# A change to a kernel

A Trainium2 kernel in raw Bass. Each change is traced through the code before it is run; then its result is given, and at the end why.

## The inputs

From the reference program:

~~~python
D_MODEL = 1024
BATCH = 1
SEQ = 256
DEPTH = 1
CHUNK = 64
EPS = 1e-6
D_CONV = D_MODEL
CONV_K = 31
SSM_EXPAND = 2
D_INNER = SSM_EXPAND * D_MODEL
SSM_HEADDIM = 64
SSM_HEADS = D_INNER // SSM_HEADDIM
SSM_GROUPS = 4
SSM_HPG = SSM_HEADS // SSM_GROUPS
SSM_STATE = 128
SSM_CONV_K = 4
N_BRANCHES = 2
IN_GLU = 2 * D_CONV
IN_Z = D_INNER
IN_XBC = D_INNER + 2 * SSM_GROUPS * SSM_STATE
IN_DT = SSM_HEADS
IN_GATE = N_BRANCHES * D_MODEL
D_IN_PROJ = IN_GLU + IN_Z + IN_XBC + IN_DT + IN_GATE
MOE_GROUPS = 8
MOE_EXPERTS_PER_GROUP = 8
N_EXPERTS = MOE_GROUPS * MOE_EXPERTS_PER_GROUP
MOE_TOP_K = 2
D_FF_EXPERT = D_MODEL // 2
MOE_BLOCK = 128
DEPTH_2 = 2
MLA_HEADS = 8
MLA_NOPE = 64
MLA_ROPE = 32
MLA_QK = MLA_NOPE + MLA_ROPE
MLA_V = 64
MLA_Q_RANK = 384
MLA_KV_RANK = 256
ROPE_BASE = 10000.0
Q_BLOCK = 128
GLA_HEADS = 4
GLA_DK = 64
GLA_DV = 128
GLA_GATE_RANK = 16
GLA_TAU = 16.0
GLA_CHUNK = 64
S5_CH = 512
S5_GROUP = 16
S5_GROUPS = S5_CH // S5_GROUP
S5_STATE = 64
def setup_inputs(seed=0):
    out = dict(first_inputs(seed))
    for name, value in second_inputs(seed + 1).items():
        if name != "x":
            out[name + "_2"] = value
    return out
def setup_inputs(seed=0):
    import zlib
    import numpy as np
    out = dict(_drawn_inputs(seed))
    spreads = {}
    factors = {'norm1_g': 7.474,
     'cv_dw_b': 8.0,
     'cv_ln_g': 8.0,
     'cv_ln_b': 8.0,
     'ssm_conv_b': 8.0,
     'd_skip': 99.575,
     'ssm_norm_g': 8.0,
     'b_grp': 8.0,
     'b_er': 7.026,
     'norm1_g_2': 2.864,
     'mla_q_norm_g_2': 8.0,
     'mla_kv_norm_g_2': 8.0,
     'mla_q_head_g_2': 8.0,
     'mla_k_head_g_2': 8.0,
     'gla_b_gate_2': 2.951,
     'gla_out_g_2': 5.898,
     's5_lam_re_2': 64.0,
     's5_lam_im_2': 16.573,
     's5_b_re_2': 31.744,
     's5_b_im_2': 31.768,
     's5_c_re_2': 32.36,
     's5_c_im_2': 32.544,
     's5_log_dt_2': 21.202,
     's5_b_glu_2': 58.622,
     'gate_b_2': 8.0,
     'norm2_g_2': 4.143}
    for name, (base, spread) in spreads.items():
        noise = np.random.default_rng([zlib.crc32(name.encode()), seed]).standard_normal(out[name].shape)
        drawn = base * np.exp(spread * noise) if base else spread * noise
        out[name] = jnp.asarray(drawn.astype(out[name].dtype))
    for name, factor in factors.items():
        out[name] = (out[name] * factor).astype(out[name].dtype)
    return out
~~~

## The kernel

This version passes the check below. Parts that the changes do not touch are left out, as marked.

~~~python
from contextlib import ExitStack
import numpy as np
import concourse.bass as bass
from concourse import mybir
F32 = mybir.dt.float32
I32 = mybir.dt.int32
U32 = mybir.dt.uint32
F32R = mybir.dt.float32r
ALU = mybir.AluOpType
ACT = mybir.ActivationFunctionType
AX = mybir.AxisListType
D = 1024
# ... lines 13 to 16 left out
NEAR = 8
NMORE = NBLK - NEAR
BLKROWS = 32
TAPS = 5
NEXP = 64
EPS = 1e-6
ROUND = 12582912.0
TWO_PI = 6.283185307179586
C1 = 6.28125
C2 = 1.93500518798828125e-3
C3 = 3.0199159819e-7
PAR = [("c", 8), ("bada", 48), ("n1g", 8), ("cw", 248), ("cb", 8), ("lng", 8), ("lnb", 8), ("sw", 96), ("sb", 24),
       ("dtb", 1), ("alog", 1), ("dsk", 16), ("sng", 16), ("n2g", 8), ("fg", 8)]
for _l in range(2):
    PAR += [(f"{_n}{_l}", _w) for _n, _w in (
        ("n1g", 8), ("qng", 3), ("kvg", 2), ("glab", 2), ("gog", 1), ("lre", 16), ("lim", 16), ("ldt", 16),
        ("s5d", 4), ("s5bg", 4), ("gateb", 24), ("n2g", 8))]
CONST = [("ident", 128), ("ones", 128), ("amask", 128), ("lmask", 128), ("before", 128), ("iota", 256), ("upto", 64),
         ("kthr", 8), ("shift", 1), ("m64", 64), ("first", 2), ("id32", 32), ("cos", 32), ("sin", 32), ("index", 1)]
ROWS = [("brt", 72), ("qhg0", 96), ("khg0", 96), ("qhg1", 96), ("khg1", 96)]
def offsets(table):
    at, out = 0, {}
    for name, width in table:
        out[name] = (at, width)
        at += width
    return out, at
# ... lines 43 to 48 stand in the diff
    "mm_pt": ("mm_x", 24), "mm_spread": ("mm_rt", 2), "ginv": ("tail", 24), "mm_q": ("x_turned", 8),
    "cut_high": ("fallen", 32), "cut_low": ("pos", 2), "gate_high": ("nt", 4), "gate_low": ("table", 2), "oc_high": ("logits", 1), "oc_low": ("dst", 2),
    "mid_mean": ("neg", 2), "mid_inverse": ("dv", 2), "out_half": ("group_sum", 2), "demodulated": ("asg", 2), "ff_high": ("high", 16), "ff_low": ("low", 16), "mm_ff": ("mm_tail", 24),
    "angle": ("ada_row", 12), "eb": ("exp", 32), "exped": ("ln1p", 1), "gate_ln": ("n1", 8), "nh": ("silu_c", 1), "w_high": ("silu_c", 9), "gelu": ("silu_c", 23), "glu": ("sg", 8),
    "groot": ("uc_high", 8), "gsq": ("xa", 24), "head_root": ("xt", 24), "mg_high": ("yc_high", 8), "n_high": ("z_high", 8), "hid_high": ("zg", 32),
    "at": ("centred", 8), "bc": ("col", 1), "branch": ("conv", 24), "fraction": ("dt", 1), "gate_in": ("gt", 4),
    "gqk": ("mod", 12), "h_mid": ("mu", 1), "h_out": ("n1_scaled", 8), "uc_sum": ("pads", 2), "head_sum": ("pads", 3), "expert_end0": ("par", 16), "expert_end1": ("x", 16), "expert_end2": ("const", 16), "hid_low": ("rest", 1), "hid_sq": ("taps", 8), "hid_sum": ("cs_parts", 1),
    "inner": ("ut", 8), "ket": ("uc_low", 8), "latent": ("uc_unit", 8), "mg": ("weighed", 32), "mg_low": ("xdt", 8), "n_low": ("y", 16),
    "n_mid": ("yc", 8), "neg_max": ("yc_low", 8), "oa": ("yz", 16), "ob": ("z_low", 8), "oc": ("zn", 16), "nl": ("eps", 2), "w_low": ("eps", 10), "outer": ("eps", 24),
}
class Line:
    def __init__(self, e, sem):
        self.e, self.sem, self.count, self.last = e, sem, {}, None
    def after(self, *results):
        for r in results:
            self.e.wait_ge(*r)
        if not results and self.last is not None:
            self.e.wait_ge(*self.last)
            self.last = None
        return self.e
    def done(self, ins, sem=None):
        sem = self.sem if sem is None else sem
        n = self.count[sem.name] = self.count.get(sem.name, 0) + 1
        ins.then_inc(sem, 1)
        self.last = (sem, n)
        return self.last
class Ring:
    def __init__(self, e, banks, named, emptied):
        self.e, self.banks, self.open, self.named, self.emptied = e, list(banks), set(), named, emptied
    def take(self, name):
        b = next(b for b in self.banks if b not in self.open)
        self.banks.remove(b)
        self.banks.append(b)
        self.open.add(b)
        self.named[name] = b
        if b in self.emptied:
            self.e.wait_ge(*self.emptied.pop(b))
# ... lines 86 to 89 left out
class Kernel:
    def __init__(self, nc, ctx, a, out):
# ... lines 92 to 100 left out
        self.par_t, self.const_t, self.rows_t = self.sb("par", [128, pn]), self.sb("const", [128, cn]), self.sb("rows", [128, rn])
        self.par = lambda name: self.par_t[:, po[name][0]:po[name][0] + po[name][1]]
# ... lines 103 to 110 left out
            self.ar = first.enter_context(nc.sbuf_tensor("ar", [128, 93, 256], F32))
# ... lines 112 to 121 left out
    def s(self, name):
        name = AFTER[name][0] if name in AFTER else name
        if name not in self.sems:
            self.sems[name] = self.ctx.enter_context(self.nc.semaphore(f"s_{name}"))
        return self.sems[name]
    def at(self, name, n):
        return self.s(name), AFTER[name][1] + n if name in AFTER else n
# ... lines 129 to 170 left out
    at = ADDED[name]
# ... lines 172 to 177 left out
    at, sums = ADDED[name], k.tiles(89, 1)[:, 0, :]
# ... lines 179 to 191 left out
        before = m - 2 if (m - 2) % 4 else m - 3
# ... lines 193 to 204 left out
def root(k, o, r, end, width):
# ... lines 206 to 209 left out
    o.done(o.after().activation(k.tiles(87, 1)[:, 0, :], k.pb[SUMS][:, 0:T], ACT.Sqrt, scale=1.0 / width, bias=k.eps), k.s("root"))
# ... lines 211 to 229 left out
def mixer_loads():
# ... lines 231 to 235 left out
    for p in range(PAIRS + 1):
        for _ in range(fills_at(p)):
            if n % 4 == 0:
                out.append(("f", n // 4))
            n += 1
        if ada_at(p):
            out.append(("ada", 4 + p // 2))
# ... lines 243 to 254 left out
def mixer_slot(k, e, what, i, shape):
    n = LOADS.index((what, i))
    e.wait_ge(*k.at(f"slot{n % 4}", 16 * (n // 4 + 1)))
    return k.slot(n % 4, shape)
def mixer_sp(k, e):
    a, w_in = k.a, k.a["w_in"]
    e.dma_start(k.par_t[:, :], a["par"]).then_inc(k.s("par"), 16)
# ... lines 262 to 281 left out
class Mix:
    def __init__(self, k):
# ... lines 284 to 291 left out
        self.cs, self.dt, self.ex = sm[:, 0, :], sm[:, 1, :], sm[:, 2, :]
# ... lines 293 to 312 left out
def split_parts(k, j):
    i = LOADS.index(SPLIT[j]) % 4
    low, high = (k.raw[:, i, :] if i < 2 else k.parts[:, i - 2, :]), k.parts[:, 2 + j % 2, :]
    return k.slot(i, [128, 8, 512]), low.rearrange("p (k n) -> p k n", k=8), high.rearrange("p (k n) -> p k n", k=8)
def split_high(k, o, j, half):
    raw, low, high = split_parts(k, j)
    n = LOADS.index(SPLIT[j])
# ... lines 320 to 349 left out
def mixer_pe(k, e, emptied):
# ... lines 351 to 364 left out
    def projection(what, blk, i):
# ... lines 366 to 372 left out
        if (what, blk) not in SPLIT:
            return product(name, mixer_slot(k, e, what, blk, [128, 8, 512]) if i == 0 else k.slot(LOADS.index((what, blk)) % 4, [128, 8, 512]), 128 * i)
        j = SPLIT.index((what, blk))
# ... lines 376 to 405 left out
    def filler():
# ... lines 407 to 412 left out
        else:
            w = k.slot(LOADS.index(("f", n // 4)) % 4, [128, 8, 512])
# ... lines 415 to 421 left out
    for i, x in enumerate((m_.dt[0:32, 0:128], m_.dt[0:32, 128:256], m_.cs[0:32, 0:128], m_.cs[0:32, 128:256], m_.rest)):
# ... lines 423 to 439 left out
    def spread(p):
        b = ring.take(("cs", p))
# ... lines 442 to 534 left out
def mixer_ac(k, e, o):
    m_ = Mix(k)
    n1, uc, xa, z, g = m_.n1, m_.uc, m_.xa, m_.z, m_.g
    e.wait_ge(*k.at("par", 16))
    e.wait_ge(*k.at("eps", 2))
    o.done(o.after().activation(k.sc, k.par("c"), ACT.Silu), k.s("silu_c"))
# ... lines 541 to 551 left out
    for i in range(8):
        e.wait_ge(*k.at("n1_scaled", i + 1))
        o.done(e.activation(n1[:, i, :], n1[:, i, :], ACT.Identity, bias=k.mod[:, i:i + 1]), k.s("n1"))
# ... lines 555 to 560 left out
    for blk in range(2):
# ... lines 562 to 564 left out
        for i in range(4):
# ... lines 566 to 568 left out
            o.done(e.activation(m_.sg[:, i, :], k.pb[k.bank["b", 4 * blk + i]][:, 0:T], ACT.Sigmoid), k.s("sg"))
    for half in range(2):
        split_high(k, o, 3, half)
    sw = k.par("sw").rearrange("p (m j) -> p m j", j=4)
    for m in range(24):
# ... lines 574 to 580 left out
        acc = k.pb[k.bank["x", m]][:, 0:T]
        o.done(e.activation(m_.xt[:, m % 3, 3:259], acc, ACT.Copy))
        o.done(e.activation(xa[:, m, :], acc, ACT.Identity, scale=sw[:, m, 3:4], bias=k.par("sb")[:, m:m + 1]), k.s("xt"))
# ... lines 584 to 588 left out
    o.done(o.after().activation(m_.ex, m_.ex, ACT.Exp, scale=-1.0))
    o.done(o.after().activation(m_.ea, k.par("alog"), ACT.Exp))
    o.done(o.after().activation(m_.ex, m_.ex, ACT.Ln, bias=1.0), k.s("ln1p"))
    fills = [0]
    def filler():
# ... lines 594 to 598 left out
        acc = k.pb[k.bank["f", n]][:, 0:T]
        if n < 16:
            o.done(e.activation(z[:, n, :], acc, ACT.Silu), k.s("zg"))
        else:
            o.done(e.activation(g[:, n - 16, :], acc, ACT.Sigmoid), k.s("zg"))
# ... lines 604 to 606 left out
    def decay(h):
        lbuf, bc = m_.lb[h % 6], k.pb[k.bank["cs", h // 2]][:, 256 * (h % 2):256 * (h % 2) + 256]
# ... lines 609 to 612 left out
        o.done(e.activation(lbuf[:, 0:128], bc[:, 0:128], ACT.Relu, scale=-1.0, bias=c0))
        o.done(e.activation(lbuf[:, 128:256], bc[:, 128:256], ACT.Relu, scale=-1.0, bias=cr))
        o.done(e.activation(lbuf[:, 256:384], bc[:, 128:256], ACT.Relu, scale=-1.0, bias=c1), k.s("fallen"))
# ... lines 616 to 657 left out
    for m in range(8):
        e.wait_ge(*k.at("uc_unit", m + 1))
        o.done(e.activation(uc[:, m, :], uc[:, m, :], ACT.Silu, scale=k.par("lng")[:, m:m + 1], bias=k.par("lnb")[:, m:m + 1]))
# ... lines 661 to 700 left out
def mixer_ve(k, e, o):
    m_ = Mix(k)
    n1, uc, xa, z, g, ut, xt = m_.n1, m_.uc, m_.xa, m_.z, m_.g, m_.ut, m_.xt
    cs, dt, ex, rest, col = m_.cs, m_.dt, m_.ex, m_.rest, m_.col
# ... lines 705 to 709 left out
    def ada_add(blk):
        e.wait_ge(*k.at("ada_columns", blk + 1))
        c0 = 4 * blk
        o.done(o.after().tensor_tensor(k.mod[:, c0:c0 + 4], k.pb[k.bank["mod", blk]][:, 0:4], k.par("bada")[:, c0:c0 + 4], ALU.add), k.s("mod"))
    e.wait_ge(*k.at("par", 16))
    for blk in range(4):
        ada_add(blk)
    o.done(o.after().scalar_tensor_tensor(m_.g1, k.mod[:, 8:16], 1.0, k.par("n1g"), ALU.add, ALU.mult))
# ... lines 718 to 727 left out
    cw = k.par("cw").rearrange("p (m j) -> p m j", j=31)
    taps, ready, made = [0], [0], {}
    def run_taps(n):
        for _ in range(min(n, ready[0] - taps[0])):
# ... lines 732 to 735 left out
            if j == 0:
                made[m] = o.done(e.tensor_scalar(uc[:, m, :], ut[:, m, 0:T], cw[:, m, 0:1], k.par("cb")[:, m:m + 1], ALU.mult, ALU.add))
# ... lines 738 to 755 left out
    sw = k.par("sw").rearrange("p (m j) -> p m j", j=4)
# ... lines 757 to 774 left out
    o.done(o.after().tensor_scalar(dt, k.pb[k.bank["dt", 0]][:, 0:T], k.par("dtb"), None, ALU.add), k.s("dt"))
# ... lines 776 to 778 left out
    for i in range(2):
        s = slice(128 * i, 128 * i + 128)
        o.done(o.after().tensor_tensor_scan(cs[:, s], k.con("ones"), ex[:, s], 0.0, ALU.mult, ALU.add))
    o.done(o.after().tensor_scalar(rest, cs[0:32, 0:128], -1.0, cs[0:32, 127:128], ALU.mult, ALU.add), k.s("rest"))
    o.done(e.memset(m_.pick_head[64:128, :].bitcast(F32), 0.0))
    o.done(e.tensor_copy(m_.pick_head[0:64, :], k.con("id32")[0:64, :]))
    t = o.done(e.tensor_copy(m_.cs_parts, cs))
    o.done(o.after(t).tensor_tensor(m_.cs_parts[32:64, :], cs[32:64, :], m_.cs_parts[32:64, :].bitcast(F32), ALU.subtract), k.s("cs_parts"))
# ... lines 787 to 806 left out
    def gather(m):
        e.wait_ge(*k.at("mixed", 2 * m + 2))
        t = o.done(e.scalar_tensor_tensor(xa[:, m, :], xa[:, m, :], k.par("dsk")[:, m:m + 1], k.pb[k.bank["y", m]][:, 0:T], ALU.mult, ALU.add), k.s("y"))
# ... lines 810 to 812 left out
    def norm(grp):
# ... lines 814 to 817 left out
        for i in range(4):
            m = 4 * grp + i
            o.done(e.scalar_tensor_tensor(z[:, m, :], z[:, m, :], k.par("sng")[:, m:m + 1], inv, ALU.mult, ALU.mult), k.s("zn"))
# ... lines 821 to 875 left out
    for j in range(8):
        if j == 6:
            yc_low(7)
            o.done(e.scalar_tensor_tensor(g2, k.mod[:, 32:40], 1.0, k.par("n2g"), ALU.add, ALU.mult))
# ... lines 880 to 887 left out
        for n in range(TAIL_GROUPS[j - 1] if j else 0, TAIL_GROUPS[j]):
            acc = k.pb[k.bank["tail", n]][:, 0:T]
            e.wait_ge(*k.at("mm_tail", n + 1))
            m = n % 8
            if n < 8:
                o.done(e.tensor_tensor(m_.yc[:, m, :], acc, g[:, 8 + m, :], ALU.mult), k.s("tail"))
            elif n < 16:
                t = o.done(e.tensor_tensor(m_.tmp[:, m % 2, :], acc, g[:, m, :], ALU.mult), k.s("tail"))
# ... lines 896 to 898 left out
            else:
                t = o.done(e.scalar_tensor_tensor(k.h[:, m, :], acc, k.mod[:, 16 + m:17 + m], k.h[:, m, :], ALU.mult, ALU.add), k.s("tail"))
# ... lines 901 to 913 left out
        self.at, self.f = 0, k.flat(8, 1280)
# ... lines 915 to 950 left out
    where, at = HOMES[n % MATRICES]
# ... lines 952 to 963 left out
def all_quads(k, e, quad, behind=None):
    for q in range(QUADS):
        if q == QUADS - 1:
            e.wait_ge(*k.at("table", 2))
# ... lines 968 to 978 left out
def moe_sp(k, e):
# ... lines 980 to 993 left out
    def quad(q):
        if q == NEAR // 4:
            e.wait_ge(*k.at("table", 2))
# ... lines 997 to 1025 left out
def moe_pe(k, e, emptied):
# ... lines 1027 to 1051 left out
    e.wait_ge(*emptied.pop(more))
    k.group(e, k.pb[more][0:64, 0:1], [(v.asg[:, i, :], ones[:, 0:1]) for i in range(2)]).then_inc(k.s("counted"), 1)
    def count_more(step):
        p = k.pb[more]
        e.wait_ge(*k.at("blocks", step))
        if step == 1:
            e.matmul(p[0:64, 2:5], k.con("upto")[0:64, :], v.nb, start=True, stop=True)
            e.matmul(p[0:64, 5:8], ones[0:64, 0:64], v.nb, start=True, stop=True).then_inc(k.s("counted"), 1)
        elif step == 2:
            e.matmul(p[0:64, 8:9], k.con("upto")[0:64, :], v.pick[:, 0:1], start=True, stop=True)
            e.matmul(p[0:64, 9:10], ones[0:64, 0:64], v.pick[:, 1:2], start=True, stop=True).then_inc(k.s("counted"), 1)
        else:
            e.matmul(p[0:1, 10:10 + NMORE], k.con("index")[0:64, :], v.cmp, start=True, stop=True)
# ... lines 1065 to 1069 left out
    def combine(q):
        if q == 0:
            for b in range(3, 7):
                e.wait_ge(*emptied.pop(b))
# ... lines 1074 to 1083 left out
    def quad(q):
# ... lines 1085 to 1100 left out
        for r in range(2):
# ... lines 1102 to 1115 left out
            ring.until(b, *k.at("gated" if r else "silu_h", q + 1))
# ... lines 1117 to 1124 left out
        e.wait_ge(*k.at("gated", q + 1))
# ... lines 1126 to 1148 left out
    e.wait_ge(*emptied.pop(SUMS))
    for m in range(8):
        emptied[3 + m // 2] = k.at("h_moe", m + 1)
    e.wait_ge(*emptied.pop(GAINED))
# ... lines 1153 to 1159 left out
def moe_ac(k, e, o):
# ... lines 1161 to 1163 left out
    o.done(o.after().activation(v.root, k.pb[SUMS][:, 0:2], ACT.Sqrt, scale=1.0 / D, bias=k.eps), k.s("root"))
# ... lines 1165 to 1167 left out
    for n in range(4):
        e.wait_ge(*k.at("n2_turned", n + 1))
        o.done(e.activation(v.nt[:, n // 2, 512 * (n % 2):512 * (n % 2) + 512], k.pb[k.bank["nt", n]][:, :], ACT.Identity, scale=v.inv[:, n // 2:n // 2 + 1]), k.s("nt"))
    for tt in range(2):
        e.wait_ge(*k.at("neg", tt + 1))
        o.done(o.after().activation(v.junk[:, tt, :], v.lg[:, tt, 0:8], ACT.Exp, bias=v.neg[:, tt:tt + 1], accum_out=v.ssum[:, tt:tt + 1]), k.s("group_sum"))
# ... lines 1174 to 1191 left out
    for m in range(8):
        e.wait_ge(*k.at("h_moe", m + 1))
# ... lines 1194 to 1196 left out
    o.done(o.after().activation(k.tiles(87, 1)[:, 0, :], k.tiles(89, 1)[:, 0, :], ACT.Sqrt, scale=1.0 / D, bias=k.eps), k.s("root"))
def moe_sum(k, m):
    return k.pb[3 + m // 2][:, 256 * (m % 2):256 * (m % 2) + 256]
def moe_ve(k, e, o):
# ... lines 1201 to 1205 left out
    o.done(e.tensor_tensor(k.misc[:, 20:28], k.par("fg"), k.par("n1g0"), ALU.mult))
    o.done(e.tensor_tensor(squared_gain(k), k.par("fg"), k.par("fg"), ALU.mult))
# ... lines 1208 to 1242 left out
    for tt in both:
        e.wait_ge(*k.at("place", tt + 1))
        p = k.pb[k.bank["place", tt]][:, 0:64].unsqueeze(1).to_broadcast([128, 2, 64])
        u.append(o.done(e.tensor_tensor(v.ppr[:, tt, :, :], v.oh[:, tt, :, :], p, ALU.mult), k.s("pos")))
# ... lines 1247 to 1258 left out
    def count_more(step):
# ... lines 1260 to 1288 left out
        else:
            o.done(o.after().tensor_scalar(k.tab[0:1, 0:NMORE], p[0:1, 10:10 + NMORE], float(NEXP - 1), None, ALU.min), k.s("table"))
            o.done(e.tensor_copy(k.tab[0:1, NMORE:NMORE + 1], v.most[0:1, :]), k.s("table"))
# ... lines 1292 to 1300 left out
    def quad(q):
# ... lines 1302 to 1335 left out
        o.done(o.after().tensor_tensor(v.hs, v.hs, k.pb[k.bank["h", 2 * q + 1]][:, :], ALU.mult), k.s("gated"))
# ... lines 1337 to 1352 left out
    for m in range(8):
        if m == 4:
            e.wait_ge(*k.at("combined", QUADS))
        t.append(o.done(e.scalar_tensor_tensor(k.h[:, m, :], moe_sum(k, m), k.mod[:, 40 + m:41 + m], k.h[:, m, :], ALU.mult, ALU.add), k.s("h_moe")))
# ... lines 1357 to 1386 left out
UNITS += [(f"gate{m}", (2736 + 128 * m, 3248 + 128 * m) if m % 4 == 0 else None, 128 * (m % 4), 128, "ac") for m in range(24)]
# ... lines 1388 to 1394 left out
    on = UNITS[i][4]
    n = sum(u[4] == on for u in UNITS)
    return f"unit_{on}", l * n + sum(u[4] == on for u in UNITS[:i + 1])
def after_unit(k, e, l, name):
    sem, n = emptied(name, l)
    e.wait_ge(*k.at(sem, n))
class Units:
# ... lines 1402 to 1410 left out
    def upto(self, name):
        self.asked = max(self.asked, AT[name] + 1)
        while self.n <= AT[name]:
            self.n += next(self.parts)
PHASES = [("squares", 0), ("sums", 0), ("roots", 0), ("latent", 0)]
for _t in range(2):
    PHASES += [(_p, _t) for _p in ("project", "heads", "head_roots", "rope_q", "turn_q", "rope_k", "turn_k", "keep_k")]
for _s in range(4):
    PHASES += [(_p, _s) for _p in ("score", "mask", "exp", "prob", "turn_p", "keep_p")]
PHASES += [(_p, 0) for _p in ("intra", "inside", "ket", "state", "st", "inner", "inner_kept", "outer", "outer_kept", "gsq", "gss", "groot", "ginv", "ob")]
SPACE = [("make", _u) for _u in range(3)] + [(_p, _u) for _u in range(8) for _p in ("demod", "scan", "out")] + [("last", _u) for _u in range(3)]
PHASES += [("rest", 0)] * (2 * len(SPACE) - len(PHASES))
TILES = [2, 2, 2, 3, 2, 1, 1, 3, 2, 1] + [1, 1, 0] + [1] * 10 + [0] * 7
FIRST_BRANCH = [0] * 23 + [1, 1, 1, 1, 2, 2, 0]
def weave(units, main, space, first_branch, settled=False, leading=False):
    units.upto("kpe1")
    for step, tiles in enumerate(TILES):
        if leading:
            units.more(tiles)
        if settled and PHASES[2 * step] == ("head_roots", 1):
            units.more(1)
            units.settle()
            tiles -= 1
        main(*PHASES[2 * step])
        first_branch(step)
        space(*SPACE[step])
        if not leading:
            units.more(tiles)
        main(*PHASES[2 * step + 1])
# ... lines 1440 to 1445 stand in the diff
class Layer:
    def __init__(self, k, l):
        self.n, self.gh = k.tiles(0, 8), k.tiles(8, 8)
        self.norm = k.tiles(91, 1)[:, 0, :]
        self.oa, self.ob, self.oc = k.tiles(8, 4), k.tiles(12, 4), k.tiles(16, 4)
        self.cq, self.ckv, self.gq, self.gk, self.gr, self.su = (k.tiles(at, n) for at, n in ((20, 3), (23, 2), (25, 2), (27, 2), (29, 4), (33, 4)))
        self.gv = k.flat(37, 1024).rearrange("p (t n) -> p t n", t=2)
        self.gate = k.tiles(41, 24)
        self.kpe = k.misc[:, 192:256].rearrange("p (t n) -> p t n", t=2)
        self.lr = k.tiles(89, 1)[:, 0, :]
        self.qt = k.scratch(0, 2048).rearrange("p (h n) -> p h n", h=8)
        self.kt = k.scratch(8, 2048).rearrange("p (h n) -> p h n", h=8)
        self.qm = k.scratch(16, 768).rearrange("p (h n) -> p h n", h=8)
        self.km = k.scratch(19, 768).rearrange("p (h n) -> p h n", h=8)
        self.pt = [k.scratch(24 + 2 * i, 512).rearrange("p (s n) -> p s n", s=4) for i in range(2)]
        self.v = k.flat(65, 1024).rearrange("p (t h n) -> p t h n", t=2, h=8)
        self.sc = [k.scratch(16 + 4 * i, 1024).rearrange("p (h n) -> p h n", h=4) for i in range(2)]
        self.sq = k.scratch(22, 768).rearrange("p (h n) -> p h n", h=8)
        self.sm = k.tiles(90, 1)[:, 0, :]
        self.rope = k.tiles(91, 2)
        self.bc = k.scratch(28, 512).rearrange("p (t n) -> p t n", t=2)
        self.x = k.scratch(30, 512).rearrange("p (t n) -> p t n", t=2)
        self.eb, self.enb, self.ke, self.gqt, self.gkt, self.ket = (k.scratch(2 * i, 512).rearrange("p (t n) -> p t n", t=2) for i in range(6))
        self.st = k.scratch(14, 768).rearrange("p (i n c) -> p i n c", i=2, n=3)
        self.at = k.scratch(17, 512).rearrange("p (b n) -> p b n", b=2)
# ... lines 1471 to 1475 left out
        self.sn, self.cs, (self.pr, self.pi, self.sx, self.sy) = buf[0:2], buf[2:4], buf[4:8]
# ... lines 1477 to 1522 left out
    at, (slot, count) = UNITS[i][2], k.held[l, name]
# ... lines 1524 to 1531 left out
    before = [FRONT[t] for t in range(s) if FRONT_HOME[t] == FRONT_HOME[s]]
# ... lines 1533 to 1561 left out
def layer_sp(k, e, l, slots):
# ... lines 1563 to 1567 left out
        at = AT[name]
# ... lines 1569 to 1571 left out
    def branch(br, i):
        name = BRANCHES[br][0]
        slots.load(e, name, i, [128, 4, 1024], w_tile(a[name][l], 0, 4, 0, 1024), ("mm_branch", 24 * l + 8 * br + 8))
# ... lines 1575 to 1601 left out
def layer_pe(k, e, l, emptied_by):
# ... lines 1603 to 1609 left out
    def unit_parts():
        for i, (name, cols, at, wide, on) in enumerate(UNITS):
# ... lines 1612 to 1640 left out
            elif name in FRONT:
                s = FRONT.index(name)
# ... lines 1643 to 1659 left out
    units = Units(unit_parts())
    def project(tt, hb, what):
        ts, at = slice(128 * tt, 128 * tt + 128), 4 * l + 2 * tt + hb
# ... lines 1663 to 1710 left out
    def main(phase, i):
# ... lines 1712 to 1733 left out
        elif phase == "exp" and i == 0:
            w = landed("lr_gate", [16, 256])
            after_unit(k, e, l, "lr")
# ... lines 1737 to 1755 left out
        elif phase == "inside":
# ... lines 1757 to 1763 left out
        elif phase == "state":
            db = [mla_ring.take(("d", 2 * l + n)) for n in range(2)]
            e.wait_ge(*k.at("ket", l + 1))
            after_unit(k, e, l, "gv1")
# ... lines 1768 to 1816 left out
    def inputs(u):
        c = u // 2
        after_unit(k, e, l, f"su{c}")
# ... lines 1820 to 1837 left out
    def space(step, u):
# ... lines 1839 to 1841 left out
        elif step == "scan" and u < 7:
# ... lines 1843 to 1845 left out
        elif step == "last" and u == 2:
            w = landed("glu", [128, 4, 512])
            e.wait_ge(*k.at("gelu", 4 * l + 4))
# ... lines 1849 to 1852 left out
    def branch(br, m, ring):
        name, x = BRANCHES[br][0], (v.oa, v.ob, v.oc)[br]
        w, at = None if br == 2 else landed(name, [128, 4, 1024]), 24 * l + 8 * br + m
        e.wait_ge(*k.at(("oa", "ob", "oc")[br], (4 * l + 4, 2 * l + 2, l + 1)[br]))
        b = ring.take(("branch", at))
        if br == 2:
# ... lines 1859 to 1871 left out
    def first_branch(step):
        for m in first_branch_of(step):
            branch(0, m, ring)
    weave(units, main, space, first_branch, leading=True)
# ... lines 1876 to 1878 left out
    for br in (1, 2):
        for m in range(8):
            branch(br, m, wide)
        if br == 1:
            units.upto("gate23")
# ... lines 1884 to 1961 left out
def space_steps_ac(k, e, o, l, part):
    p = Layer(k, l).p
    if part == 0:
        o.done(o.after().activation(p["st"], k.par(f"ldt{l}"), ACT.Exp), k.s("s5_step"))
# ... lines 1966 to 1970 left out
def space_steps_ve(k, e, o, l, part):
    p, li = Layer(k, l).p, k.par(f"lim{l}")
    def tt_(to, x, y, op, sem=None):
        o.done(o.after().tensor_tensor(to, x, y, op), sem)
    def ts_(to, x, s1, s2, op0, op1, sem=None):
        o.done(o.after().tensor_scalar(to, x, s1, s2, op0, op1), sem)
    def stt_(to, x, s1, y, op0, op1, sem=None):
        o.done(o.after().scalar_tensor_tensor(to, x, s1, y, op0, op1), sem)
    if part == 0:
        ts_(p["lr"], k.par(f"lre{l}"), -1e-4, None, ALU.min, ALU.bypass)
# ... lines 1981 to 2001 left out
        ts_(p["ph"], p["r"], 1.0 / TWO_PI, None, ALU.mult, ALU.bypass, k.s("s5_phase"))
        tt_(p["u"], p["lr"], p["lr"], ALU.mult)
        tt_(p["w"], li, li, ALU.mult)
        tt_(p["m2"], p["u"], p["w"], ALU.add)
        o.done(o.after().reciprocal(p["m2"], p["m2"]))
    elif part == 4:
        tt_(p["u"], p["re"], p["lr"], ALU.mult)
        tt_(p["w"], p["im"], li, ALU.mult)
        tt_(p["cr"], p["u"], p["w"], ALU.add)
        tt_(p["cr"], p["cr"], p["m2"], ALU.mult)
        tt_(p["u"], p["im"], p["lr"], ALU.mult)
        tt_(p["w"], p["re"], li, ALU.mult)
        tt_(p["ci"], p["u"], p["w"], ALU.subtract)
        tt_(p["ci"], p["ci"], p["m2"], ALU.mult)
def layer_ac(k, e, o, l):
    v = Layer(k, l)
    if l:
        root(k, o, ROOT["in1"], "in1", D)
    e.wait_ge(*k.at("n_in", 8 * l + 8))
    def unit_parts():
        for i, (name, cols, at, wide, on) in enumerate(UNITS):
            if on == "ac":
                e.wait_ge(*k.at("mm_unit", NUNIT * l + i + 1))
                acc = k.pb[k.bank["unit", l, i]][:, 0:T]
                if name.startswith("gate"):
# ... lines 2027 to 2033 stand in the diff
                if name == "cq2":
                    for j in range(8):
                        o.done(e.activation(v.fh[:, j, :], v.n[:, j, :], ACT.Copy), k.s("front_high"))
            for s in FRONT_BEHIND.get(name, ()):
                front_high(k, o, l, s)
            yield 1
    units = Units(unit_parts(), behind=1)
    def main(phase, i):
        if phase == "squares":
            o.after()
            after_unit(k, e, l, "cq1")
            for n in range(5):
                o.done(e.activation(v.lsq[:, n, :], v.cq[:, n, :] if n < 3 else v.ckv[:, n - 3, :], ACT.Square), k.s("square"))
        elif phase == "roots":
            e.wait_ge(*k.at("squared_sum", SQ[f"ckv{l}"] + 2))
            e.wait_ge(*k.at("inverse", ROOT[f"cq{l}"]))
            o.done(e.activation(k.tiles(87, 1)[:, 0, :], k.pb[SUMS][:, 0:T], ACT.Sqrt, scale=1.0 / 384, bias=k.eps), k.s("root"))
            o.done(e.activation(v.lroot, k.pb[SUMS][:, T:2 * T], ACT.Sqrt, scale=1.0 / 256, bias=k.eps), k.s("root"))
        elif phase == "head_roots":
            e.wait_ge(*k.at("head_sum", 4 * l + 2 * i + 2))
            for n in range(2):
                o.done(e.activation(v.sm[:, 32 * n + 8:32 * n + 16], v.sm[:, 32 * n:32 * n + 8], ACT.Sqrt, scale=1.0 / 96, bias=k.eps), k.s("head_root"))
        elif phase in ("rope_k", "keep_k"):
            n = 0 if phase == "rope_k" else 1
            for hb in range(2):
                at = 8 * l + 4 * i + 2 * n + hb
                e.wait_ge(*k.at("mm_turn", at + 1))
                p = k.pb[k.bank["qkt", at]][0:96, :].rearrange("p (h n) -> p h n", h=4)
                o.done(e.activation((v.qt, v.kt)[n][0:96, 4 * hb:4 * hb + 4, 128 * i:128 * i + 128], p, ACT.Copy), k.s("qkt"))
        elif phase == "exp":
            nk, at = 128 * (i // 2 + 1), 64 + 16 * (i % 2)
            e.wait_ge(*k.at("neg_max", 4 * l + i + 1))
            for j in range(4):
                x = v.sc[i % 2][:, j, 0:nk]
                o.done(e.activation(x, x, ACT.Exp, bias=v.sm[:, at + j:at + j + 1], accum_out=v.sm[:, at + 4 + j:at + 5 + j]), k.s("exped"))
        elif phase == "turn_p" and i == 0:
            e.wait_ge(*k.at("gate_in", 2 * l + 2))
            o.done(o.after().activation(v.x, v.bc, ACT.Abs))
            o.done(o.after().activation(v.x, v.x, ACT.Exp, scale=-1.0))
            o.done(o.after().activation(v.x, v.x, ACT.Ln, bias=1.0), k.s("gate_ln"))
        elif phase == "mask" and i == 3:
            e.wait_ge(*k.at("bc", l + 1))
            e.wait_ge(*k.at("mm_s", 8 * l + 8))
            o.done(e.activation(v.eb, v.bc, ACT.Exp), k.s("eb"))
            o.done(e.activation(v.enb, v.bc, ACT.Exp, scale=-1.0), k.s("eb"))
            for n in range(2):
# ... lines 2080 to 2085 stand in the diff
            for n in range(2):
                o.done(e.activation(v.gsq[:, 2 * n:2 * n + 2, :], v.ob[:, 2 * n:2 * n + 2, :], ACT.Square), k.s("gsq"))
        elif phase == "groot":
# ... lines 2089 to 2094 stand in the diff
        for q in range(2):
            o.done(e.activation(v.sn[u % 2][:, q, :], k.con("iota"), ACT.Identity, scale=v.p["ph"][:, 2 * u + q:2 * u + q + 1]), k.s("angle"))
    def table(u):
        s, c = v.sn[u % 2], v.cs[u % 2]
        e.wait_ge(*k.at("fraction", 8 * l + u + 1))
        t = o.done(e.activation(c, s, ACT.Abs))
        o.done(o.after(t).activation(s, s, ACT.Sin, scale=6.283185))
        o.done(e.activation(c, c, ACT.Sin, scale=-6.283185, bias=k.quarter), k.s("waves"))
    def gelu(c):
        e.wait_ge(*k.at("s5_y", 4 * l + c + 1))
        o.done(e.activation(v.oc[:, c, :], v.oc[:, c, :], ACT.Gelu_apprx_tanh), k.s("gelu"))
    def space(step, u):
        if step == "make" and u == 1:
# ... lines 2108 to 2121 stand in the diff
                o.done(e.activation(v.sg[:, m, :], k.pb[k.bank["glu", 4 * l + m]][:, 0:T], ACT.Sigmoid, bias=k.par(f"s5bg{l}")[:, m:m + 1]), k.s("glu"))
    e.wait_ge(*k.at("s5_phase", l + 1))
    angle(0)
    weave(units, main, space, lambda step: None, settled=True)
    cut_high(k, o, l, 0)
    e.wait_ge(*k.at("mm_out", 8 * l + 8))
    for m in range(8):
        if m == 7:
            e.wait_ge(*k.at("oc", l + 1))
        o.done(e.activation(v.gate_high[m], v.n[:, m, :], ACT.Copy), k.s("gate_high"))
    cut_high(k, o, l, 1)
    for m in range(4):
        o.done(e.activation(v.oc_high[:, m, :], v.oc[:, m, :], ACT.Copy), k.s("oc_high"))
    cut_high(k, o, l, 2)
    units.upto("gate23")
    ff_high(k, o, l, 0)
    for m in range(8):
        e.wait_ge(*k.at("mg", 16 * l + 8 + m + 1))
        o.done(e.activation(v.mgh[:, m, :], v.mg[:, m, :], ACT.Copy), k.s("mg_high"))
    for j in range(NSPLIT):
        if j == 0:
            ff_high(k, o, l, 1)
        elif j < NSPLIT - 1:
            ff_high(k, o, l, j + 1)
        if l == 0 and j == 11:
            e.wait_ge(*k.at("hid_low", 32))
            for part in range(2):
                space_steps_ac(k, e, o, 1, part)
        for i in range(4):
# ... lines 2151 to 2165 left out
            elif j in (13, 17):
# ... lines 2167 to 2174 left out
                o.done(e.activation(v.gh[:, m, :], k.h[:, m, :], ACT.Identity, scale=k.par("n1g1")[:, m:m + 1]), k.s("gh"))
# ... lines 2176 to 2185 left out
def layer_ve(k, e, o, l):
# ... lines 2187 to 2194 left out
    def unit_parts():
        for i, (name, cols, at, wide, on) in enumerate(UNITS):
            if on == "ve":
                e.wait_ge(*k.at("mm_unit", NUNIT * l + i + 1))
                to, _ = unit_place(v, name)
                acc = k.pb[k.bank["unit", l, i]]
                if i < NLEAD:
                    o.done(e.tensor_tensor(to, acc[:, 0:T], norm, ALU.mult), k.s("unit_ve"))
                else:
                    o.done(e.tensor_copy(to, acc[0:16, 0:T] if name == "lr" else acc[:, 0:wide]), k.s("unit_ve"))
            yield 1
    units = Units(unit_parts(), behind=1)
    units.upto("cq0")
# ... lines 2208 to 2211 left out
    units.upto("cq1")
# ... lines 2213 to 2238 left out
    def main(phase, i):
        if phase == "latent":
# ... lines 2241 to 2245 left out
            after_unit(k, e, l, "ckv1")
            o.after()
            for n in range(3):
                o.done(e.scalar_tensor_tensor(v.cq[:, n, :], v.cq[:, n, :], k.par(f"qng{l}")[:, n:n + 1], inv, ALU.mult, ALU.mult), k.s("latent"))
            for n in range(2):
                o.done(e.scalar_tensor_tensor(v.ckv[:, n, :], v.ckv[:, n, :], k.par(f"kvg{l}")[:, n:n + 1], v.linv, ALU.mult, ALU.mult), k.s("latent"))
# ... lines 2252 to 2278 left out
        elif phase == "mask":
# ... lines 2280 to 2298 left out
        elif phase == "prob":
# ... lines 2300 to 2304 left out
            if i == 0:
                e.wait_ge(*k.at("mm_gate", l + 1))
                b = k.pb[k.bank["gate_in", l]]
                for n in range(2):
                    o.done(e.tensor_scalar(v.bc[:, n, :], b[:, 256 * n:256 * n + 256], k.par(f"glab{l}")[:, n:n + 1], None, ALU.add), k.s("gate_in"))
        elif phase == "exp" and i == 3:
            after_unit(k, e, l, "gr2")
# ... lines 2312 to 2334 left out
        elif phase == "inside":
# ... lines 2336 to 2352 left out
                        t[n] = o.done(o.after(t[n]).scalar_tensor_tensor(v.st[:, n, c, :], v.st[:, n, c - 1, :], v.eb[:, n, 64 * c + 63:64 * c + 64], d, ALU.mult, ALU.add),
                                      k.s("st") if (n, c) == (1, 2) else None)
        elif phase == "inner_kept":
            o4 = v.ob.rearrange("p h (t c n) -> p h t c n", t=2, c=2)
            e.wait_ge(*k.at("mm_inner", l + 1))
            for c in range(2):
                o.done(e.tensor_copy(o4[:, :, :, c, :], k.pb[k.bank["ib", 2 * l + c]][:, :].rearrange("p (h t n) -> p h t n", h=4, t=2)), k.s("inner"))
        elif phase == "outer_kept":
            e.wait_ge(*k.at("mm_outer", l + 1))
            o.after()
            for hp in range(2):
                for n in range(2):
                    to = v.ob[:, 2 * n + hp, 64:256]
                    o.done(e.tensor_tensor(to, to, k.pb[k.bank["eb", 2 * l + hp]][:, 256 * n + 64:256 * n + 256], ALU.add), k.s("outer") if n else None)
            o.done(o.after().tensor_tensor(v.gr, v.gr, v.ob, ALU.mult))
        elif phase == "ginv":
            e.wait_ge(*k.at("groot", l + 1))
            o.done(o.after().reciprocal(v.ginv, v.groot), k.s("ginv"))
        elif phase == "ob":
            for n in range(2):
                hs = slice(2 * n, 2 * n + 2)
                e.wait_ge(*k.at("mm_spread", 2 * l + n + 1))
                o.done(e.scalar_tensor_tensor(v.ob[:, hs, :].rearrange("p h n -> p (h n)"), v.gr[:, hs, :].rearrange("p h n -> p (h n)"), k.par(f"gog{l}"),
                                              k.pb[k.bank["spread", 2 * l + n]][:, :], ALU.mult, ALU.mult), k.s("ob"))
    def fraction(u):
        s, c = v.sn[u % 2], v.cs[u % 2]
# ... lines 2379 to 2384 stand in the diff
        e.wait_ge(*k.at("waves", 8 * l + u + 1))
        if u or l:
            e.wait_ge(*k.at("mm_out", 8 * l + u))
        o.after()
        vr, vi = k.pair[:, :, 0:256], k.pair[:, :, 256:512]
        o.done(e.tensor_tensor(v.pr, vr, c, ALU.mult))
        t1 = o.done(e.tensor_tensor(v.sx, vi, s, ALU.mult))
        o.done(e.tensor_tensor(v.pi, vi, c, ALU.mult))
        t2 = o.done(e.tensor_tensor(v.sy, vr, s, ALU.mult), k.s("demodulated"))
        o.done(o.after(t1).tensor_tensor(v.pr, v.pr, v.sx, ALU.add))
        o.done(o.after(t2).tensor_tensor(v.pi, v.pi, v.sy, ALU.subtract))
    def scan(u):
        s, c = v.sn[u % 2], v.cs[u % 2]
        o.after()
        done = []
        for z, w in ((v.sx, v.pr), (v.sy, v.pi)):
            for q in range(2):
                mg = p["mag"][:, 2 * u + q:2 * u + q + 1].to_broadcast([128, 256])
                t = o.done(e.tensor_tensor_scan(z[:, q, :], mg, w[:, q, :], 0.0, ALU.mult, ALU.add))
# ... lines 2404 to 2409 stand in the diff
        o.done(o.after(t2).tensor_tensor(v.sy, v.sy, c, ALU.mult), k.s("scanned"))
    def s5_y(g):
        e.wait_ge(*k.at("mm_out", 8 * l + 2 * g + 2))
        o.done(e.scalar_tensor_tensor(v.oc[:, g, :], v.su[:, g, :], k.par(f"s5d{l}")[:, g:g + 1], k.pb[4][:, 0:T], ALU.mult, ALU.add), k.s("s5_y"))
    def space(step, u):
        if step == "make" and u == 0:
            front_low(k, o, l, 1)
            front_low(k, o, l, 2)
            fraction(0)
            if l == 0:
                for m in range(8):
                    o.done(e.scalar_tensor_tensor(k.h[:, m, :], k.h[:, m, :], k.par("fg")[:, m:m + 1], final_norm(k), ALU.mult, ALU.mult), k.s("h_final"))
            front_low(k, o, l, 3)
            front_low(k, o, l, 4)
        elif step == "demod":
            if u in (2, 4, 6):
# ... lines 2426 to 2433 stand in the diff
        elif step == "last" and u == 2:
            e.wait_ge(*k.at("glu", 4 * l + 4))
            o.done(o.after().tensor_tensor(v.oc, v.oc, v.sg, ALU.mult), k.s("oc"))
    e.wait_ge(*k.at("s5_bc", 320 * (l + 1)))
    crb, cib = (p[n].unsqueeze(2).to_broadcast([128, 16, 32]) for n in ("cr", "ci"))
    wide = [b.rearrange("p q n -> p (q n)").rearrange("p (s n) -> p s n", s=16) for b in (v.pr, v.pi, v.sx)]
    o.done(o.after().tensor_tensor(wide[0], v.ct[1], cib, ALU.mult))
    o.done(e.tensor_tensor(wide[1], v.ct[0], cib, ALU.mult))
    t1 = o.done(e.tensor_tensor(wide[2], v.ct[1], crb, ALU.mult))
    t2 = o.done(e.tensor_tensor(v.ct[0], v.ct[0], crb, ALU.mult))
    o.done(o.after(t1).scalar_tensor_tensor(v.ct[1], wide[1], -1.0, wide[2], ALU.mult, ALU.subtract), k.s("s5_c"))
    o.done(o.after(t2).tensor_tensor(v.ct[0], v.ct[0], wide[0], ALU.subtract), k.s("s5_c"))
    def branch(br, m):
# ... lines 2447 to 2453 stand in the diff
            t = o.done(e.tensor_tensor(v.tmp[:, m % 2, :], acc, g, ALU.mult), k.s("branch"))
            o.done(o.after(t).tensor_tensor(v.mg[:, m, :], v.mg[:, m, :], v.tmp[:, m % 2, :], ALU.add), k.s("mg"))
# ... lines 2456 to 2462 stand in the diff
        o.done(e.tensor_tensor(v.mgl[:, m, :], v.mg[:, m, :], v.mgh[:, m, :].bitcast(F32), ALU.subtract), k.s("mg_low"))
    cut_low(k, o, l, 0)
    after_unit(k, e, l, "gate15")
    for m in range(8):
        e.wait_ge(*k.at("gate_high", 8 * l + m + 1))
        o.done(e.tensor_tensor(v.gate_low[:, m, :], v.n[:, m, :], v.gate_high[m].bitcast(F32), ALU.subtract), k.s("gate_low"))
    for m in range(8):
        branch(1, m)
    cut_low(k, o, l, 1)
    for m in range(4):
        e.wait_ge(*k.at("oc_high", 4 * l + m + 1))
        o.done(e.tensor_tensor(v.oc_low[:, m, :], v.oc[:, m, :], v.oc_high[:, m, :].bitcast(F32), ALU.subtract), k.s("oc_low"))
    cut_low(k, o, l, 2)
    units.upto("gate23")
    ff_low(k, o, l, 0)
    for m in range(8):
        branch(2, m)
        if m:
            mg_low(m - 1)
    mg_low(7)
    def hid_low(m):
        e.wait_ge(*k.at("hid_high", 32 * l + m + 1))
        return o.done(e.tensor_tensor(v.low[m], v.hsq[:, m % 2, :], v.high[m].bitcast(F32), ALU.subtract), k.s("hid_low"))
    def n_low(m):
        e.wait_ge(*k.at("n_high", 8 * l + m + 1))
        o.done(e.tensor_tensor(v.nl[:, m, :], v.n[:, m, :], v.nh[:, m, :].bitcast(F32), ALU.subtract), k.s("n_low"))
    low_done = [None, None]
    for j in range(NSPLIT):
# ... lines 2491 to 2503 left out
        for i in range(4):
            m = 4 * j + i
            if j < 2:
                e.wait_ge(*k.at("mm_ff", 72 * l + m + 1))
                t = o.done(e.tensor_tensor(k.h[:, m, :], k.pb[k.bank["ff", 72 * l + m]][:, 0:T], k.h[:, m, :], ALU.add), k.s("h_mid"))
                o.done(o.after(t).tensor_scalar(v.n[:, m, :], k.h[:, m, :], k.par(f"n2g{l}")[:, m:m + 1], None, ALU.mult), k.s("n_mid"))
# ... lines 2510 to 2541 left out
def layer_po(k, e, l):
    v = Layer(k, l)
    e.wait_ge(*(k.at("mm_ff", 72) if l else k.at("h_moe", 1)))
    e.memset(k.flat(57, 2048), 0.0).then_inc(k.s("s5_zero"), 1)
    e.wait_ge(*k.at("s5_zero", l + 1))
    for i, part in enumerate(("re", "im")):
        sb, sc = k.a[f"s5b_{part}{l}"], k.a[f"s5c_{part}{l}"]
        for par in range(2):
            for q in range(4):
                p0 = 32 * q + 16 * par
                e.dma_start(v.bt[i][p0:p0 + 16, :, 64 * par:64 * par + 64], sb.rearrange("(t q) i p -> q i t p", q=8)[2 * q + par]).then_inc(k.s("s5_bc"), 16)
            e.dma_start(v.ct[i][64 * par:64 * par + 64, :, 16 * par:16 * par + 16], sc.rearrange("(s g) p i -> g p s i", g=2)[par]).then_inc(k.s("s5_bc"), 16)
# ... lines 2554 to 2599 left out
def lay_out(i):
# ... lines 2601 to 2609 left out
    for l in range(2):
        j = {n[:-2]: v[l] for n, v in i.items() if n.endswith("_2")}
        cols |= {f"n1g{l}": fm(j["norm1_g"]), f"qng{l}": fm(j["mla_q_norm_g"]), f"kvg{l}": fm(j["mla_kv_norm_g"]),
                 f"glab{l}": fm(j["gla_b_gate"]), f"gog{l}": fm(j["gla_out_g"]), f"lre{l}": fm(j["s5_lam_re"]),
                 f"lim{l}": fm(j["s5_lam_im"]), f"ldt{l}": fm(np.repeat(j["s5_log_dt"], 64)), f"s5d{l}": fm(j["s5_d"]),
                 f"s5bg{l}": fm(j["s5_b_glu"]), f"gateb{l}": fm(j["gate_b"]), f"n2g{l}": fm(j["norm2_g"])}
# ... lines 2616 to 2619 left out
    table = np.zeros((128, sum(w for _, w in PAR)), np.float32)
    for name, (at, width) in offsets(PAR)[0].items():
        table[:cols[name].shape[0], at:at + width] = cols[name]
    line = np.zeros((1, sum(w for _, w in ROWS)), np.float32)
    for name, (at, width) in offsets(ROWS)[0].items():
        line[0, at:at + width] = rows[name]
    out |= {"par": table, "rows": line, "const": constants(), "xT": np.ascontiguousarray(i["x"][0].T),
# ... lines 2627 to 2634 left out
def constants():
# ... lines 2636 to 2641 left out
    made = {"ident": p == q, "ones": np.ones((128, 128)), "amask": np.where(q <= p, 0.0, -3.0e38), "lmask": q >= p,
            "before": p < q, "iota": np.broadcast_to(np.arange(256), (128, 256)), "upto": (p <= q)[:, 0:64],
            "first": p % 64 == 32 * q[:, 0:2], "id32": p % 32 == q[:, 0:32], "m64": q[:, 0:64] >= p % 64,
            "index": p, "kthr": np.arange(8) * BLKROWS + 65536.0 * ((p < NEAR) & (q[:, 0:8] == 0)), "shift": BLKROWS * (NEAR - (p < NEAR)), "cos": np.cos(ang), "sin": np.sin(ang)}
# ... lines 2646 to 2661 left out
~~~

## The check

Each version is built for the chip and then run in the instruction-level simulator with its race detector on. The run must end, and the outputs must be finite and agree with the reference within bounds. A version can fail by a data race, a semaphore race, a deadlock, NaN or inf, wrong values, a read of memory that it has not written, or a refusal by the build. The simulator fills memory that was never written with NaN and refuses most reads of bytes that still belong to an earlier tile. The race detector takes semaphore waits and drains, with what follows from them, as order. Queue order serves between TensorE's matmuls and transposes, except in the row-tile case below; on another engine it does not order a compute instruction's write after an earlier compute instruction's read, whatever the distance. It also counts as data races, when nothing orders them, two engines on one PSUM bank and 32-partition quadrant, reads included; two matmuls from different row tiles of one tiling mode into one bank and quadrant; and two Pool instructions in which different Q7 cores both read or both write the same 16 partitions, the cores being counted from each operand's start partition. A wait on an engine's compute instruction covers its earlier compute instructions. Most reads of SBUF or PSUM bytes last written under another tensor's name are refused, padding included.

## Change 1, to the kernel above

~~~diff
--- before.py
+++ after.py
@@ -43,6 +43,7 @@
 AFTER = {
     "last_low": ("ex", 2), "squares_added": ("lg", 3),
     "front_high": ("counted", 4), "front_low": ("blocks", 3), "unit_high": ("n2_turned", 4), "unit_low": ("w_rt", 16),
+    "gated": ("h_moe", 8),
     "gss": ("hg", 9), "st": ("logits_turned", 1), "mm_state": ("place", 2),
     "mm_branch": ("ada_columns", 12), "mm_gate": ("ada_rows", 12), "mm_glu": ("cb", 4), "mm_in": ("cs_row", 16), "mm_inner": ("dt_turned", 1),
     "mm_intra": ("mean_sum", 1), "mm_ket": ("mixed", 32), "mm_kv": ("mm_a", 8), "mm_o": ("mm_b", 8), "mm_out": ("mm_dt", 1), "mm_outer": ("mm_f", 32),
@@ -1440,6 +1441,7 @@
         if settled:
             units.settle()
     units.upto("gate15")
+MASKED = [u for u in range(8) if PHASES[2 * SPACE.index(("scan", u)) + 1][0] == "mask"]
 def first_branch_of(step):
     at = sum(FIRST_BRANCH[:step])
     return range(at, at + FIRST_BRANCH[step]) if step >= 0 else range(0)
@@ -2027,7 +2029,7 @@
                     m = int(name[4:])
                     if m >= 16:
                         e.wait_ge(*k.at("branch", 24 * l + 8))
-                    o.done(e.activation(v.gate[:, m % 16, :], acc, ACT.Sigmoid, bias=k.par(f"gateb{l}")[:, m:m + 1]), k.s("unit_ac"))
+                    o.done(e.activation(v.gate[:, m % 16, :], acc, ACT.Sigmoid if m >= 16 else ACT.Identity, bias=k.par(f"gateb{l}")[:, m:m + 1]), k.s("unit_ac"))
                 else:
                     to, func = unit_place(v, name)
                     o.done(e.activation(to, acc, func), k.s("unit_ac"))
@@ -2080,6 +2082,8 @@
                 for c in range(4):
                     s = slice(64 * c, 64 * c + 64)
                     o.done(e.activation(v.ke[:, n, s], v.bc[:, n, s], ACT.Exp, scale=-1.0, bias=v.bc[:, n, 64 * c + 63:64 * c + 64]), k.s("eb"))
+        elif phase == "inside":
+            gate_group(0)
         elif phase == "gsq":
             e.wait_ge(*k.at("outer", 2 * l + 2))
             e.wait_ge(*k.at("mm_pt", 6 * l + 6))
@@ -2089,6 +2093,10 @@
             e.wait_ge(*k.at("mm_o", 4 * l + 4))
             e.wait_ge(*k.at("gss", l + 1))
             o.done(e.activation(v.groot, k.pb[k.bank["gss", l]][:, 0:T], ACT.Sqrt, scale=1.0 / 128, bias=k.eps), k.s("groot"))
+    def gate_group(br):
+        units.upto(f"gate{8 * br + 7}")
+        x = v.gate[:, 8 * br:8 * br + 8, :]
+        o.done(o.after().activation(x, x, ACT.Sigmoid), k.s("gated"))
     def angle(u):
         if u >= 2:
             e.wait_ge(*k.at("scanned", 8 * l + u - 1))
@@ -2108,14 +2116,17 @@
             table(0)
         elif step == "demod" and u < 7:
             angle(u + 1)
-        elif step == "scan" and u in (2, 4, 6):
-            gelu(u // 2 - 1)
-        elif step == "out" and u < 7:
+        elif step == "scan":
+            if u in MASKED:
+                table(u + 1)
+            if u in (2, 4, 6):
+                gelu(u // 2 - 1)
+        elif step == "out" and u < 7 and u not in MASKED:
             table(u + 1)
         elif step == "last" and u == 1:
             gelu(3)
         elif step == "last" and u == 2:
-            units.upto("gate15")
+            gate_group(1)
             e.wait_ge(*k.at("scanned", 8 * l + 8))
             for m in range(4):
                 e.wait_ge(*k.at("mm_glu", 4 * l + m + 1))
@@ -2379,6 +2390,7 @@
         e.wait_ge(*k.at("angle", 2 * (8 * l + u + 1)))
         o.done(o.after().tensor_scalar(c, s, ROUND, ROUND, ALU.add, ALU.subtract))
         o.done(o.after().tensor_tensor(s, s, c, ALU.subtract), k.s("fraction"))
+    open_scan = []
     def demodulate(u):
         s, c = v.sn[u % 2], v.cs[u % 2]
         e.wait_ge(*k.at("mm_in", 8 * l + u + 1))
@@ -2404,6 +2416,12 @@
             done.append(t)
         if u == 6:
             keep_o(3)
+        if u in MASKED:
+            open_scan.append((u, done))
+        else:
+            remodulate(u, done)
+    def remodulate(u, done):
+        s, c = v.sn[u % 2], v.cs[u % 2]
         t1 = o.done(o.after(done[0]).tensor_tensor(v.pr, v.sx, c, ALU.mult))
         t2 = o.done(o.after(done[1]).scalar_tensor_tensor(v.pi, v.sy, -1.0, s, ALU.mult, ALU.mult))
         o.done(o.after(t1).tensor_tensor(v.sx, v.sx, s, ALU.mult))
@@ -2426,8 +2444,10 @@
                 s5_y(u // 2 - 1)
             demodulate(u)
         elif step == "scan":
+            if u in MASKED:
+                fraction(u + 1)
             scan(u)
-            if u < 7:
+            if u < 7 and u not in MASKED:
                 fraction(u + 1)
         elif step == "last" and u == 0:
             s5_y(3)
@@ -2447,7 +2467,10 @@
         at = 24 * l + 8 * br + m
         acc, g = k.pb[k.bank["branch", at]][:, 0:T], v.gate[:, (8 * br + m) % 16, :]
         e.wait_ge(*k.at("mm_branch", at + 1))
-        after_unit(k, e, l, f"gate{8 * br + m}")
+        if br < 2:
+            e.wait_ge(*k.at("gated", 2 * l + br + 1))
+        else:
+            after_unit(k, e, l, f"gate{8 * br + m}")
         if br == 0:
             o.done(e.tensor_tensor(v.mg[:, m, :], acc, g, ALU.mult), k.s("branch"))
         else:
@@ -2456,7 +2479,11 @@
     def first_branch(step):
         for m in first_branch_of(step - 1):
             branch(0, m)
-    weave(units, main, space, first_branch)
+    def main_then_scan(phase, i):
+        main(phase, i)
+        if open_scan:
+            remodulate(*open_scan.pop())
+    weave(units, main_then_scan, space, first_branch)
     first_branch(len(TILES))
     def mg_low(m):
         e.wait_ge(*k.at("mg_high", 8 * l + m + 1))
~~~

### Trace

1. The diff in order.
- `AFTER` gains `"gated": ("h_moe", 8)`, so the name "gated" now resolves to semaphore s_h_moe with offset 8.
- `MASKED` lists the scan units u whose step ends with a "mask" phase.
- ScalarE gate units: m < 16 uses Identity, m >= 16 keeps Sigmoid. Buffer v.gate.
- ScalarE "inside" calls `gate_group(0)`. The new helper applies Sigmoid in place over 8 tiles of v.gate and increments k.s("gated").
- ScalarE `space`: `table(u + 1)` moves to the scan for MASKED u, and `gate_group(1)` replaces `units.upto("gate15")` in "last" 2.
- VectorE: `scan` is split into scans and `remodulate` through `open_scan`. `fraction(u + 1)` comes before the scan for MASKED u.
- VectorE `branch`: br < 2 waits `k.at("gated", 2 * l + br + 1)`.
- VectorE `main_then_scan` runs the postponed `remodulate` after the main phase.

2. How does a name resolve? `s(self, name)` does `name = AFTER[name][0] if name in AFTER else name`, and `at` returns `AFTER[name][1] + n`. Both act on every use of the name in the file. The older table entries start at `"last_low"`, and the printed rows hold neither "gated" nor "h_moe" as a key. So "gated" had its own semaphore before the change.

3. Is "gated" already used elsewhere? Yes, in the MoE part.
- `moe_ve`, in quad(q): `o.done(o.after().tensor_tensor(v.hs, v.hs, k.pb[k.bank["h", 2 * q + 1]][:, :], ALU.mult), k.s("gated"))`.
- `moe_pe`, in quad(q): `ring.until(b, *k.at("gated" if r else "silu_h", q + 1))`, then `e.wait_ge(*k.at("gated", q + 1))`.

The diff touches none of these. They now mean s_h_moe: the increment adds 1 to s_h_moe, and the wait for quad q asks s_h_moe >= 8 + q + 1.

4. Counts for the first trip. Before the change, q = 0 waited s_gated >= 1 and VectorE's first multiply gave 1. After it, TensorE waits s_h_moe >= 9. VectorE's quad 0 raises s_h_moe from 0 to 1.

5. Can the missing 8 come from elsewhere? In the MoE part the other incrementers are the eight `o.done(e.scalar_tensor_tensor(k.h[:, m, :], moe_sum(k, m), ...), k.s("h_moe"))`. They stand after VectorE's quads in its stream. From m == 4 on they wait `k.at("combined", QUADS)`, and they read `moe_sum`, the banks TensorE fills in `combine`. So at most four of them could pass without the last combine, and even those come behind every VectorE quad.

6. Can VectorE run nine quads ahead? Each quad reads `k.pb[k.bank["h", 2 * q + 1]]`, written by TensorE's r loop for that quad. PSUM has 8 banks, and each quad takes an "h" bank for r = 0 and for r = 1. At most a handful of quads could be in flight even if lines left out issued some early. TensorE's printed order is the r loop for q, then the wait on gated q + 1. So with TensorE held at q = 0, VectorE lacks the products of a later quad and stops near s_h_moe = 1.

7. The middle and last trips would ask 8 + q + 1 against q + 1 delivered increments, a gap of 8 each time. They are never reached. ScalarE's silu of a later quad needs the same TensorE products, so it stops as well.

8. Does an early count open other waits? `layer_po` at l = 0 waits `k.at("h_moe", 1)` and then does `e.memset(k.flat(57, 2048), 0.0)`. The first gated increment now meets that wait, while MoE quads are still due. Whether tiles 57 to 64 hold expert weights depends on `HOMES`, which is left out, as is any Pool work before it. A data race there is possible before the simulator stops, but the printed lines do not settle it.

9. What of the later uses? In the layer, `gate_group` increments s_h_moe from ScalarE, while VectorE increments it in MoE. VectorE's wait for l = 0, br = 0 asks 9, which QUADS + 8 would already exceed without any gate group. That would leave the Sigmoid unordered with the branch read. ScalarE's own `Line.count` for that semaphore also starts at 0, so its `last` would be (s_h_moe, 1). These are real faults, but they lie behind the MoE wait.

10. MASKED by hand. Scan u sits at SPACE index 4 + 3u, so the phase index is 9 + 6u. The mask phases are at 21 + 6s. The match gives u = 2, 3, 4, 5. The first such trip, u = 2, on VectorE: fraction(3) waits angle(3), which ScalarE issued at demod 2. Then come the scans, mask 0, and remodulate(2). ScalarE's table(3) waits fraction count 8l + 4, given before the scan. No cycle forms.

11. Does fraction(3) overwrite live waves? It writes sn[1] and cs[1]. Their last VectorE reader was remodulate(1), whose final multiply increments "scanned", and angle(3) waits for scanned 8l + 2. `o.after()` orders the remaining VectorE work. Remodulate(2) uses sn[0] and cs[0], and angle(4) waits for its scanned count. Unit 5 is the last postponed one, popped after mask 3. Unit 6 returns to the old order.

12. Are the gate units legal? Identity with a bias from PSUM into SBUF, then an in-place Sigmoid over eight contiguous tiles, 2048 elements, is an ordinary ScalarE form. "inside" is phase 45, step 22. VectorE's first branch(0, 0) comes at step 24, since FIRST_BRANCH[23] is used one step late. With a semaphore of its own this order would hold.

13. Weighing. The name collision makes TensorE wait for s_h_moe >= 9 at MoE quad 0, while only gated increments that need TensorE's own progress can arrive. That holds on every schedule. The Pool memset race of step 8 could be reported sooner, but rests on unseen buffer homes. The layer races come after the stall. The forecast is a deadlock in the MoE part.

Verdict before the run: it deadlocks (chance of passing: 3 in 100).

### Result

The version failed with a data race.

~~~text
RaceCondition: Single-core race (core 0)
WRITE(ar) without proper synchronization with prior op WRITE(ar) that updates s_expert2 to 32, but this WRITE only waited on s_expert2 >= 16. The prior op is SDMA packets on HWDGE queue of SP (qSPDynamicHW) engines 0,1,2,3,4,5,6,7,8,9,10,11,12,13,14,15 (#55 on engine 0).
Prior Instruction I-151 :  SP DMACopy out=[dt.float32@ar_set+15616:[[23808, 128], [1, 2048]]] in=[dt.float32@in_w1_set+2097152:[[4096, 128], [1, 2048]]] queue=qSPDynamicHW mode=Copy oob_is_err=True cce_op=AluOpType.bypass single_packet=False ant_dge_precooked=True  update:S[s_expert2]+=16
Current Instruction I-22371 :  PL Memset wait:S[s_h_moe]>=1 out=[dt.float32@ar_set+14592:[[23808, 128], [1, 2048]]] mode=Const constant=0  update:S[s_s5_zero]++1
~~~

## Trying a fix

Step 8 found it, from the name clash of step 3: the Pool memset I-22371 passes s_h_moe >= 1 on a MoE "gated" increment, while s_expert2 has only been waited to 16, not 32. The layer's Sigmoid groups need a name of their own; "gates_made" occurs nowhere printed.

~~~diff
--- before.py
+++ after.py
@@ -44,5 +44,5 @@
     "last_low": ("ex", 2), "squares_added": ("lg", 3),
     "front_high": ("counted", 4), "front_low": ("blocks", 3), "unit_high": ("n2_turned", 4), "unit_low": ("w_rt", 16),
-    "gated": ("h_moe", 8),
+    "gates_made": ("h_moe", 8),
     "gss": ("hg", 9), "st": ("logits_turned", 1), "mm_state": ("place", 2),
     "mm_branch": ("ada_columns", 12), "mm_gate": ("ada_rows", 12), "mm_glu": ("cb", 4), "mm_in": ("cs_row", 16), "mm_inner": ("dt_turned", 1),
@@ -2097,5 +2097,5 @@
         units.upto(f"gate{8 * br + 7}")
         x = v.gate[:, 8 * br:8 * br + 8, :]
-        o.done(o.after().activation(x, x, ACT.Sigmoid), k.s("gated"))
+        o.done(o.after().activation(x, x, ACT.Sigmoid), k.s("gates_made"))
     def angle(u):
         if u >= 2:
@@ -2469,5 +2469,5 @@
         e.wait_ge(*k.at("mm_branch", at + 1))
         if br < 2:
-            e.wait_ge(*k.at("gated", 2 * l + br + 1))
+            e.wait_ge(*k.at("gates_made", 2 * l + br + 1))
         else:
             after_unit(k, e, l, f"gate{8 * br + m}")
~~~

MoE "gated" gets its own semaphore back, and s_h_moe stands at 8 before ScalarE's groups add 1 to 4, since moe_ac waits for all eight. Earlier waits on s_h_moe stay safe. ScalarE's Line counts that semaphore from 0, so a bare o.after() directly behind a group would be weak, but other ScalarE work follows each group in the printed order. The moved scans and tables, never reached before, are the remaining risk. Chance of passing: 83 in 100.

The patched version passed the check.

The run confirms the name clash as the cause; the patched version was not run on a chip. The patch cures the fault: MoE's "gated" has its own semaphore again, and the layer's groups raise s_h_moe only after its eight `h_moe` updates. It gives up no part of the change and adds no order. The three renamed lines were tested only together. The printed lines show no other place to mend.

## Why change 1 failed

A wait for a count protects memory only if the count cannot be reached before the last use of that memory has ended. Before the change s_h_moe rose only at the eight `h_moe` updates, which stand behind all quads in VectorE's stream. A chip would be harmed too: the Trainium skill's DMA page says only the full completion count means all data landed, so weights or zeros can be lost.

The trace in hindsight. Steps 2 to 4 found the collision, and step 8 named the very memset and the wait that opens too early. Step 8 then left the race open because of unseen homes, and step 13 ranked the stall first.

The guard itself was the evidence: `e.wait_ge(*(k.at("mm_ff", 72) if l else k.at("h_moe", 1)))` stands directly before `e.memset(k.flat(57, 2048), 0.0)`. In the kernel before the change it holds the memset behind all MoE quads, which points to MoE use of those tiles.

Timing also favoured the race. The increment that opens this wait is the first "gated" one, and TensorE goes on to its wait for 9 at about that point. A checker that reports races as accesses occur can meet the memset before the simulator runs out of work. A stall argued to hold on every schedule need not be what is reported first.

Step 9's unordered branch read is absent from the patched version: its eight `h_moe` increments precede the "gates_made" waits of 9 to 12. The per-engine `last` of (s_h_moe, 1) that step 9 notes remains there. Step 9 was wrong to call it a real fault: in the printed order another `o.done` replaces it before any bare `o.after()` uses it. The counts of steps 10 to 12 hold.

To carry over. When a change aliases a semaphore name onto another semaphore, list every existing use of both names. Then check each low-threshold wait on the shared semaphore for early release as well as each high one for a stall, since the early release can be reported first.
